# A change to a kernel

A Trainium2 kernel in raw Bass. Each change is traced through the code before it is run; then its result is given, and at the end why.

## The inputs

From the reference program:

~~~python
D_MODEL = 1024
BATCH = 1
SEQ = 512
DEPTH = 2
HEAD_DIM = 64
A_HEADS = 8
A_KV_HEADS = 2
B_GROUPS = ((128, 1), (512, 4), (2048, 16))
B_HEADS_PER_GROUP = 4
B_HEADS = len(B_GROUPS) * B_HEADS_PER_GROUP
GRID_W = 64
ROPE_THETA = 10000.0
Q_BLOCK = 128
N_EXPERTS = 16
N_GROUPS = 4
EXPERTS_PER_GROUP = N_EXPERTS // N_GROUPS
TOP_K = 2
D_EXPERT = 256
LN_EPS = 1e-5
RMS_EPS = 1e-6
DN_ALPHA = (2.0 * DEPTH) ** 0.25
DN_BETA = (8.0 * DEPTH) ** -0.25
A_Q = A_HEADS * HEAD_DIM
A_KV = A_KV_HEADS * HEAD_DIM
B_W = B_HEADS * HEAD_DIM
B_OUT = B_HEADS_PER_GROUP * HEAD_DIM
N_IN = A_Q + 2 * A_KV + 3 * B_W + 2 * D_MODEL
IN_SPLITS = (A_Q, A_Q + A_KV, A_Q + 2 * A_KV, A_Q + 2 * A_KV + B_W,
             A_Q + 2 * A_KV + 2 * B_W, A_Q + 2 * A_KV + 3 * B_W)
EPS = 1e-6
D_FF = 4 * D_MODEL
N_EVEN = (DEPTH + 1) // 2
N_ODD = DEPTH // 2
CHUNK = 128
BLOCK_Q = 128
REL_BUCKETS = 32
REL_MAX_DIST = 128
N_BIAS_HEADS = 8
SSD_D_INNER = D_MODEL
SSD_HEAD_DIM = 64
SSD_GROUPS = 4
def setup_inputs(seed=0):
    out = dict(first_inputs(seed))
    for name, value in second_inputs(seed + 1).items():
        if name != "x":
            out[name + "_2"] = value
    return out
def setup_inputs(seed=0):
    import zlib
    import numpy as np
    out = dict(_drawn_inputs(seed))
    spreads = {}
    factors = {'b_ada': 3.191,
     'q_norm_g': 8.0,
     'k_norm_g': 21.918,
     'router_bias': 2.669,
     'e_conv_b_2': 5.899,
     'e_D_2': 16.072,
     'o_sinks_2': 8.0}
    for name, (base, spread) in spreads.items():
        noise = np.random.default_rng([zlib.crc32(name.encode()), seed]).standard_normal(out[name].shape)
        drawn = base * np.exp(spread * noise) if base else spread * noise
        out[name] = jnp.asarray(drawn.astype(out[name].dtype))
    for name, factor in factors.items():
        out[name] = (out[name] * factor).astype(out[name].dtype)
    return out
~~~

## The kernel

This version passes the check below. Parts that the changes do not touch are left out, as marked.

~~~python
import itertools
import math
from contextlib import ExitStack, contextmanager
import numpy as np
import concourse.bass as bass
from concourse import mybir
F32 = mybir.dt.float32
F32R = mybir.dt.float32r
ALU = mybir.AluOpType
ACT = mybir.ActivationFunctionType
AX = mybir.AxisListType.X
P = 128
S = 512
NT = S // P
D = 1024
KD = D // P
DEPTH = 2
HD = 64
# ... lines 19 to 37 left out
class Link:
    def __init__(self, eng, sem):
        self.eng, self.sem, self.n, self.base = eng, sem, 0, 0
    def __call__(self, ins):
        self.n += 1
        ins.then_inc(self.sem, 1)
        self.eng.wait_ge(self.sem, self.base + self.n)
@contextmanager
def stage(nc, names):
    nc.reset_free_semaphores(sorted(nc.free_semaphores))
    with ExitStack() as c:
        sems = [c.enter_context(nc.semaphore(fresh(n))) for n in names.split()]
        with nc.Block() as block:
            yield (block, *sems)
        nums = sorted(s.num for s in sems)
# ... lines 53 to 68 left out
def warm_up(k, pe, bank, n=12):
    for _ in range(n):
        pe.matmul(k.ps[:, bank, 0:P], k.ident[:], k.ident[:], start=True, stop=True)
class Weights:
    NAMES = "half0_landed half1_landed high_done low_done half_read"
    def __init__(self, k, sems):
        self.k = k
        self.landed, (self.high, self.low, self.read) = sems[0:2], sems[2:5]
    def load(self, sp, u, i, pairs):
        sp.wait_ge(self.low, 2 * u + i + 1)
        for dst, src in pairs:
# ... lines 80 to 86 left out
    def split_low(self, pool, u, i, words=HALF):
        pool.wait_ge(self.high, 2 * u + i + 1)
        self.k.nc.gpsimd.tensor_tensor(self.k.parts[1][:, i, 0:words], self.k.ring[:, i, 0:words],
                                       self.k.parts[0][:, i, 0:words].bitcast(F32), ALU.subtract).then_inc(self.low, 1)
# ... lines 91 to 169 left out
        self.ps = c.enter_context(nc.psum_tensor("ps", [P, 8, 512], F32))
# ... lines 171 to 199 left out
def start_up(k, x_source, w, sums):
    nc, A = k.nc, k.A
    with ExitStack() as c:
        craw = c.enter_context(nc.sbuf_tensor(fresh("craw"), [P, 2, KD], F32))
        slots = c.enter_context(nc.sbuf_tensor(fresh("first_slots"), [P, 4, KD, 512], F32))
        acc = c.enter_context(nc.sbuf_tensor(fresh("first_acc"), [P, 4, 512], F32))
        block, in_landed, x_landed, *landed, cond_done, acc_done, stored, step = c.enter_context(
            stage(nc, "in_landed x_landed w0 w1 w2 w3 cond_done acc_done stored step"))
        @block.sync
        def _(sp):
# ... lines 210 to 215 left out
            for i in range(4):
                sp.wait_ge(acc_done, i + 1)
                sp.dma_start(sums[:, 512 * i:512 * (i + 1)], acc[:, i, :]).then_inc(stored, 16)
            sp.wait_ge(stored, 64)
# ... lines 220 to 225 left out
        def _(dve):
# ... lines 227 to 229 left out
            for i in range(4):
# ... lines 231 to 233 left out
                for q in range(1, KD):
                    ins = V.scalar_tensor_tensor(a, slots[:, i, q, :], k.cond[:, 0, q:q + 1], a, ALU.mult, ALU.add)
                    if q < KD - 1:
                        link(ins)
                ins.then_inc(acc_done, 1)
class SideModulation:
    NAMES = "side0_landed side1_landed side0_stored side1_stored side_sum side_step"
    def __init__(self, k, c, sems, which, w, dst):
        self.k, self.which, self.w, self.dst = k, which, w, dst
        self.landed, self.stored, (self.sum, self.step) = sems[0:2], sems[2:4], sems[4:6]
        self.slots = c.enter_context(k.nc.sbuf_tensor(fresh("side_slots"), [P, 2, KD, P], F32))
        self.acc = c.enter_context(k.nc.sbuf_tensor(fresh("side_acc"), [P, 2, P], F32))
    def start(self, dve):
        dve.nop().then_inc(self.sum, 2)
        for i in range(2):
            dve.nop().then_inc(self.stored[i], 16)
# ... lines 250 to 252 left out
    def work(self, dve, s, i, round_):
        V, slot = self.k.nc.vector, self.slots[:, i]
# ... lines 255 to 257 left out
        dve.wait_ge(self.stored[i], 16 * round_ + 16)
        V.tensor_reduce(self.acc[:, i, :], slot.rearrange("p k n -> p n k"), AX, ALU.add).then_inc(self.sum, 1)
    def store(self, eng, s, i):
        eng.wait_ge(self.sum, s + 3)
        eng.dma_start(self.dst(s, i), self.acc[:, i, :]).then_inc(self.stored[i], 16)
    def end(self, eng, n):
        for i in range(2):
            eng.wait_ge(self.stored[i], 16 * (n // 2) + 16)
class SideColumns:
    NAMES = "cols0_landed cols1_landed cols0_stored cols1_stored cols_sum cols_step"
    def __init__(self, k, c, sems, which, width=SIDE):
        self.k, self.which, self.width = k, which, width
        self.landed, self.stored, (self.sum, self.step) = sems[0:2], sems[2:4], sems[4:6]
        self.slots = c.enter_context(k.nc.sbuf_tensor(fresh("cols_slots"), [P, 2, KD, width], F32))
        self.acc = c.enter_context(k.nc.sbuf_tensor(fresh("cols_acc"), [P, 2, width], F32))
    def start(self, dve):
        dve.nop().then_inc(self.sum, 2)
        for i in range(2):
            dve.nop().then_inc(self.stored[i], 16)
    def load(self, sp, s, i, src):
        sp.wait_ge(self.sum, s + 1)
        sp.dma_start(self.slots[:, i], src).then_inc(self.landed[i], 16)
    def work(self, dve, s, i, round_):
        V, slot, acc, cond = self.k.nc.vector, self.slots[:, i], self.acc[:, i, :], self.k.cond[:, self.which, :]
        dve.wait_ge(self.landed[i], 16 * round_ + 16)
        dve.wait_ge(self.stored[i], 16 * round_ + 16)
        V.tensor_scalar(acc, slot[:, 0, :], cond[:, 0:1], None, ALU.mult).then_inc(self.step, 1)
        for q in range(1, KD):
            dve.wait_ge(self.step, 7 * s + q)
            ins = V.scalar_tensor_tensor(acc, slot[:, q, :], cond[:, q:q + 1], acc, ALU.mult, ALU.add)
            ins.then_inc(self.sum if q == KD - 1 else self.step, 1)
    def store(self, eng, s, i, dst):
        eng.wait_ge(self.sum, s + 3)
        eng.dma_start(dst, self.acc[:, i, :]).then_inc(self.stored[i], 16)
    def end(self, eng, n):
        for i in range(2):
            eng.wait_ge(self.stored[i], 16 * (n // 2) + 16)
class ModulationTail:
    NAMES = "b_landed sums_landed ones_done b_done sum_done mod_done"
    def __init__(self, k, c, sems, sums, b, n, out, plus_one, gains):
        sb = lambda n_, s: c.enter_context(k.nc.sbuf_tensor(fresh(n_), s, F32))
        self.k, self.sums, self.b, self.n, self.out, self.plus_one, self.gains = k, sums, b, n, out, plus_one, gains
        self.b_landed, self.landed, self.ones_done, self.b_done, self.sum_done, self.mod_done = sems
        self.acc, self.raw, self.ones, self.bcol = sb("sums", [P, n, P]), sb("braw", [n + 16, P]), sb("ones_m", [P, 1]), sb("bcol", [P, n + 16])
        self.nr = n + (16 if gains is not None else 0)
    def load(self, sp):
        n = self.n
        sp.dma_start(self.acc[:], self.sums).then_inc(self.landed, 16)
        sp.dma_start(self.raw[0:n, :], self.b.rearrange("(j p) -> j p", p=P)).then_inc(self.b_landed, 16)
        if self.gains is not None:
            sp.dma_start(self.raw[n:n + 16, :], self.gains.rearrange("g (k p) -> (g k) p", p=P)).then_inc(self.b_landed, 16)
        sp.wait_ge(self.landed, 16)
    def add_up(self, pe):
        k, nr = self.k, self.nr
        pe.wait_ge(self.b_landed, 16 if self.gains is None else 32)
        pe.transpose(k.ps[:, 7, 0:nr], self.raw[0:nr, :], k.ident[0:nr, 0:nr]).then_inc(self.b_done, 1)
        pe.wait_ge(self.landed, 16)
        pe.wait_ge(self.ones_done, 1)
        for j in range(self.n):
            mm = pe.matmul(k.ps[:, 6, j:j + 1], self.acc[:, j, :], self.ones[:], start=True, stop=True)
        mm.then_inc(self.sum_done, 1)
    def start(self, dve):
        self.k.nc.vector.memset(self.ones[:], 1.0).then_inc(self.ones_done, 1)
    def finish(self, dve, link):
        V, k, n, nr, bcol, out = self.k.nc.vector, self.k, self.n, self.nr, self.bcol, self.out
        dve.wait_ge(self.b_done, 1)
        link(V.tensor_copy(bcol[:, 0:nr], k.ps[:, 7, 0:nr]))
        for a in self.plus_one:
            link(V.tensor_scalar(bcol[:, a:a + KD], bcol[:, a:a + KD], 1.0, None, ALU.add))
        dve.wait_ge(self.sum_done, 1)
        link(V.tensor_tensor(out[:, 0:n], k.ps[:, 6, 0:n], bcol[:, 0:n], ALU.add))
        if self.gains is not None:
            link(V.tensor_tensor(out[:, 8:24], out[:, 8:24], bcol[:, n:n + 16], ALU.mult))
        dve.nop().then_inc(self.mod_done, 1)
def norm_to_hT(k, out, rms, eps, scale, shift, affine=None, store=None, src=None, mod=None):
    nc = k.nc
    src = k.x if src is None else src
    rounds = 1 if affine is None or store is not None else 2
    with ExitStack() as c:
        sb = lambda n, s: c.enter_context(nc.sbuf_tensor(fresh(n), s, F32))
        xn = k.ring[:].rearrange("p b n -> p (b n)").rearrange("p (t d) -> p t d", t=NT)
# ... lines 339 to 346 stand in the diff
        def _(sp):
            if tail is not None:
                tail.load(sp)
            if affine is not None:
                for i in range(2):
                    sp.dma_start(gb[:, i, :], bcast(affine[i], 0, P)).then_inc(gb_landed, 16)
                sp.wait_ge(gb_landed, 32)
            if store is not None:
                for t in range(NT):
                    sp.wait_ge(x_done, t + 1)
                    sp.dma_start(store[t], src[:, t, :]).then_inc(stored, 16)
                sp.wait_ge(stored, 16 * NT)
        @block.vector
        def _(dve):
            link = Link(dve, step)
            V = nc.vector
            def statistics(r, t):
                V.bn_stats(st[:, t, 0, :], src[:, t, 0:512])
                link(V.bn_stats(st[:, t, 1, :], src[:, t, 512:D]))
                link(V.bn_aggr(mv[:, t, :], st[:, t, :, :].rearrange("p a b -> p (a b)")))
                v = tmp[:, r, t:t + 1]
                var = mv[:, t, 1:2]
                if rms:
                    link(V.tensor_tensor(v, mv[:, t, 0:1], mv[:, t, 0:1], ALU.mult))
                    link(V.tensor_tensor(v, v, var, ALU.add))
                    var = v
                V.tensor_scalar(v, var, eps, None, ALU.add).then_inc(var_done, 1)
            def invert(r, t):
                dve.wait_ge(root_done, r * NT + t + 1)
                f = rstd[:, r, t:t + 1]
                if rms:
                    V.reciprocal(f, f).then_inc(factors, 1)
                else:
                    link(V.reciprocal(f, f))
                    V.scalar_tensor_tensor(nb[:, r, t:t + 1], mv[:, t, 0:1], -1.0, f, ALU.mult, ALU.mult).then_inc(factors, 1)
            def affine_rows(t):
                dve.wait_ge(normed, t + 1)
                x = src[:, t, :]
                link(V.tensor_tensor(x, x, gb[:, 0, :], ALU.mult))
                ins = V.tensor_tensor(x, x, gb[:, 1, :], ALU.add)
                if store is not None:
                    ins.then_inc(x_done, 1)
                else:
                    link(ins)
            if tail is not None:
                tail.start(dve)
            for r in range(rounds):
                for t in range(NT):
                    if r == 1:
                        affine_rows(t)
                    statistics(r, t)
                    if t >= 1:
                        invert(r, t - 1)
                invert(r, NT - 1)
                if r == 0 and affine is not None:
                    dve.wait_ge(gb_landed, 32)
            if store is not None:
                for t in range(NT):
                    affine_rows(t)
# ... lines 406 to 423 stand in the diff
                act.wait_ge(factors, r * NT + t + 1)
                dst = xn[:, t, :] if r == rounds - 1 and store is None else src[:, t, :]
                if rms:
                    ins = nc.scalar.activation(dst, src[:, t, :], ACT.Copy, scale=rstd[:, r, t:t + 1])
                else:
                    ins = nc.scalar.activation(dst, src[:, t, :], ACT.Identity, scale=rstd[:, r, t:t + 1], bias=nb[:, r, t:t + 1])
                ins.then_inc(normed, 1)
            for r in range(rounds):
                for t in range(NT):
                    act.wait_ge(var_done, r * NT + t + 1)
                    nc.scalar.activation(rstd[:, r, t:t + 1], tmp[:, r, t:t + 1], ACT.Sqrt).then_inc(root_done, 1)
                    if t >= 1:
                        normalise(r, t - 1)
                normalise(r, NT - 1)
# ... lines 438 to 456 stand in the diff
        def _(pe):
            if store is None:
                def transposes(t, qs):
                    pe.wait_ge(normed, (rounds - 1) * NT + t + 1)
                    for q in qs:
                        mm = pe.transpose(k.ps[:, q, t * P:(t + 1) * P], xn[:, t, q * P:(q + 1) * P], k.ident[:])
                        if t == NT - 1:
                            mm.then_inc(t_done, 1)
                if tail is None:
                    for t in range(NT):
                        transposes(t, range(KD))
                else:
                    for t in range(NT):
                        if t == 2:
                            tail.add_up(pe)
                        transposes(t, range(6))
                    pe.wait_ge(tail.mod_done, 1)
                    for t in range(NT):
                        transposes(t, (6, 7))
def in_projection(k, w, hT, T, w_side, side_out):
    nc = k.nc
    plan = [(0, 512, "qa"), (512, 512, "kva v0")] + [(C_QKD + 512 * i, 512, "qkd") for i in range(3)] + [(C_VD + 256, 512, "vc")]
    plan += [(C_GATE + 512 * i, 512, "gate") for i in range(4)]
    with ExitStack() as c:
        v0c = T["v0c"]
        block, *sems, free_act, free_dve, step = c.enter_context(
            stage(nc, f"{Weights.NAMES} {SideModulation.NAMES} free_act free_dve step"))
        W = Weights(k, sems[0:5])
        side = SideModulation(k, c, sems[5:], 0, lambda s, i: w_side(s), lambda s, i: side_out(s))
        ST = 6 * KD
        side_tiles = lambda u: range(ST * u // len(plan), ST * (u + 1) // len(plan))
        @block.sync
        def _(sp):
            for u, (c0, n, kind) in enumerate(plan):
                for i in range(2):
                    if kind in ("qkd", "gate"):
                        W.load(sp, u, i, [(W.raw(i, KD, 256), w[:, :, c0 + 256 * i:c0 + 256 * (i + 1)])])
                    elif kind == "kva v0":
                        v, ks = W.raw(i, KD // 2, n), slice(4 * i, 4 * i + 4)
                        W.load(sp, u, i, [(v[:, :, 0:256], w[:, ks, c0:c0 + 256]), (v[:, :, 256:512], w[:, ks, C_VD:C_VD + 256])])
                    else:
                        W.load(sp, u, i, [(W.raw(i, KD // 2, n), w[:, 4 * i:4 * i + 4, c0:c0 + n])])
                for s in side_tiles(u):
                    side.load(sp, s, s % 2)
        @block.tensor
        def _(pe):
            W.start_read(pe)
            for u, (c0, n, kind) in enumerate(plan):
                if u >= 2:
                    pe.wait_ge(free_act, u - 1)
                    pe.wait_ge(free_dve, u - 1)
                if kind in ("qkd", "gate"):
                    feature_unit(k, pe, W, hT, u, u % 2)
                else:
                    token_unit(k, pe, W, hT, u, u % 2, n)
        @block.gpsimd
        def _(pool):
            W.start_low(pool)
            for u in range(len(plan)):
                for i in range(2):
                    W.split_low(pool, u, i)
        @block.scalar
        def _(act):
            for u in range(len(plan) + 1):
                if u < len(plan):
                    for i in range(2):
                        W.split_high(act, u, i, 16 * u + (32 if u else 16))
                v, kind, b = u - 1, plan[u - 1][2], (u - 1) % 2
                if u == 0:
                    for s in side_tiles(u):
                        side.store(act, s, s % 2)
                    continue
                W.done(act, v, 0 if kind == "qkd" else 1)
                for j in range(4 if kind == "gate" else 2):
                    p = k.ps[:, 4 * b + j, :]
                    if kind == "gate":
                        last = nc.scalar.activation(T["gates"][:, 4 * (v - 6) + j, :], p, ACT.Sigmoid)
                    elif kind == "qkd":
                        dst, p, mul = qkd_dst(T, 4 * (v - 2) + j, p)
                        last = nc.scalar.activation(dst, p, ACT.Copy, scale=mul)
# ... lines 537 to 582 left out
        dst, mul = T["q0T"][:, m, :], HD ** -0.5
    elif m < 6:
        dst, mul = T["qcT"][:, m - 2, :], HD ** -0.5
    elif m < 8:
        dst, mul = T["k0T"][:, m - 6, REACH:REACH + S], 1.0
    else:
        dst, mul = T["kcT"][:, m - 8, :], 1.0
    if m % 6 < 2:
        p = p.rearrange("p (r i) -> p i r", r=CLS)
        dst = dst.rearrange("p (i r) -> p i r", r=CLS)
    return dst, p, mul
def rope_qk(k, gq, gk, T, mod):
    nc = k.nc
    NH = A_HEADS + A_KV
    with ExitStack() as c:
# ... lines 598 to 606 left out
        block, in_landed, sq_done, ms_done, root_done, ro_done, t_done, out_a, step, *sems = c.enter_context(
            stage(nc, f"in_landed sq_done ms_done root_done ro_done t_done out_a step {ModulationTail.NAMES}"))
        tail = ModulationTail(k, c, sems, *mod)
# ... lines 610 to 617 left out
        def _(act):
# ... lines 619 to 623 left out
            nc.scalar.activation(ms[:], ms[:], ACT.Sqrt).then_inc(root_done, 1)
            for q in range(3, 6):
                act.wait_ge(t_done, q + 1)
# ... lines 627 to 631 left out
        def _(dve):
# ... lines 633 to 637 left out
            dve.wait_ge(root_done, 1)
# ... lines 639 to 641 left out
            for t in range(NT):
# ... lines 643 to 653 left out
                link(nc.vector.tensor_tensor(po[:, :, :, 0], po[:, :, :, 0], t1[:], ALU.subtract))
# ... lines 655 to 661 left out
            for q in range(3):
                dve.wait_ge(t_done, q + 1)
# ... lines 664 to 666 left out
        def _(pe):
            tail.add_up(pe)
            for t in range(NT):
                pe.wait_ge(ro_done, t + 1)
                for q in range(6):
                    src = ro[:, t, 2 * q:2 * q + 2, :] if q < 4 else k2[:, t, 2 * (q - 4):2 * (q - 4) + 2, :]
                    mm = pe.transpose(k.ps[:, q, t * P:(t + 1) * P], src.rearrange("p h d -> p (h d)"), k.ident[:])
                    if t == NT - 1:
                        mm.then_inc(t_done, 1)
def attention(k, units, loads=()):
    nc = k.nc
    with ExitStack() as c:
# ... lines 679 to 681 left out
        bank = (0, 1, 6, 7)
# ... lines 683 to 686 left out
        block, s_ready, max_done, exp_done, t_ready, t_out, o_ready, o_out, step, moved = c.enter_context(
            stage(nc, "s_ready max_done exp_done t_ready t_out o_ready o_out step moved"))
# ... lines 689 to 724 left out
        def _(act):
            for i in range(N):
# ... lines 727 to 731 left out
                src = k.ps[:, bank[i % 4], 0:W(i)] if u.get("bias") is None else sc[:, i % 2, 0:W(i)]
                l = u["l"] if u.get("l") is not None else ls[:, i % 4:i % 4 + 1]
                if u.get("sink") is not None:
                    nc.scalar.activation(es[:, i % 4:i % 4 + 1], u["sink"], ACT.Exp, bias=nm[:, i % 4:i % 4 + 1])
                nc.scalar.activation(pr[:, i % 4, 0:W(i)], src, ACT.Exp, bias=nm[:, i % 4:i % 4 + 1],
                                     accum_out=l).then_inc(exp_done, 1)
        @block.vector
        def _(dve):
            link = Link(dve, step)
            for ahead in range(N + 3):
                i = ahead
                if i < N:
# ... lines 744 to 749 left out
                    if u.get("bias") is None:
                        nc.vector.tensor_reduce(n, s, AX, ALU.max, negate=True).then_inc(max_done, 1)
                    else:
# ... lines 753 to 755 left out
                        link(nc.vector.tensor_tensor_reduce(sc[:, i % 2, 0:W(i)], s, u["bias"], 1.0, 2 * NEG, ALU.add, ALU.max, m))
# ... lines 757 to 780 left out
def combine_groups(k, T, rows):
# ... lines 782 to 784 left out
    with ExitStack() as c:
        sb = lambda n, s: c.enter_context(nc.sbuf_tensor(fresh(n), s, F32))
        U0 = sb("U0c", [P, CLS, BG, HD + 2])
        M = sb("Mx", [P, 16])
# ... lines 789 to 791 left out
        block, moved, f_in, f_done, ob_done, t_done, out_act, step, row_done, row_out = c.enter_context(
            stage(nc, "moved f_in f_done ob_done t_done out_act step row_done row_out"))
        U = [U0[:].rearrange("p t h d -> p (t h) d"), T["U1"][:].rearrange("p t h d -> p (t h) d"),
# ... lines 795 to 802 left out
        def _(dve):
# ... lines 804 to 810 left out
            for g in range(3):
                ins = nc.vector.tensor_tensor(f[:, g, :], U[g][:, :, HD + 1], M[:], ALU.subtract)
            ins.then_inc(f_in, 1)
# ... lines 814 to 825 left out
            for q in range(6):
                dve.wait_ge(out_act, q + 1)
                link(nc.vector.tensor_tensor(T["oT"][1][:, q, :], k.ps[:, q, :], T["oT"][0][:, q, :].bitcast(F32), ALU.subtract))
        @block.scalar
        def _(act):
            act.wait_ge(f_in, 1)
            nc.scalar.activation(f[:], f[:], ACT.Exp).then_inc(f_done, 1)
            for q in range(6):
                act.wait_ge(t_done, q + 1)
# ... lines 835 to 837 left out
        def _(pe):
# ... lines 839 to 845 left out
            for q in range(4):
                for t in range(NT):
                    mm = pe.transpose(k.ps[:, q, t * P:(t + 1) * P], T["oa"][:, t, q * P:(q + 1) * P], k.ident[:])
                mm.then_inc(t_done, 1)
            pe.wait_ge(ob_done, 1)
            for q in range(2):
# ... lines 852 to 854 left out
                mm.then_inc(t_done, 1)
def branches(k, wa, wb, wo, T, grow, w_side, side_out):
    nc = k.nc
    with ExitStack() as c:
        tmp = c.enter_context(nc.sbuf_tensor(fresh("tmp_b"), [P, 2, 2, S], F32))
        mT = pair_of(nc, c, "merged", [P, KD, S])
        block, *sems, pair_out, merged, res_out, step = c.enter_context(
            stage(nc, f"{Weights.NAMES} {SideColumns.NAMES} pair_out merged res_out step"))
        W = Weights(k, sems[0:5])
        side = SideColumns(k, c, sems[5:], 1)
# ... lines 865 to 909 left out
        def _(dve):
# ... lines 911 to 913 left out
            for m in range(KD):
# ... lines 915 to 922 left out
                V.tensor_tensor(mT[1][:, m, :], t1, mT[0][:, m, :].bitcast(F32), ALU.subtract).then_inc(merged, 1)
# ... lines 924 to 946 left out
def moe(k, l, hT, wg, wu, wd, grow):
    nc = k.nc
    G = N_EXP // EPG
    U = BlockUnits()
    with ExitStack() as c:
# ... lines 952 to 954 left out
        rb, before = sb("rb", [P, N_EXP]), sb("before_sb", [P, 4, 4])
# ... lines 956 to 968 left out
        xb, ex = sb("x_block", [P, 2, D]), sb("x_exact", [P, KD, P])
# ... lines 970 to 983 left out
        (block, in_landed, pk_landed, w_split, ones_done, logit, score, score_t, mask_done, ranked, rows_done, of_done,
         raw0, raw1, raw2, raw3, x0_landed, x1_landed, high, low_dve, low_pool, unit_read, t_done, ex_done, xs_done,
         sg_done, act_done, at_done, ah_done, al_done, y_done, y0_stored, y1_stored, step) = c.enter_context(
            stage(nc, "in_landed pk_landed w_split ones_done logit score score_t mask_done ranked rows_done of_done "
                      "raw0 raw1 raw2 raw3 x0_landed x1_landed high low_dve low_pool unit_read t_done ex_done xs_done "
# ... lines 989 to 997 left out
        def _(sp):
# ... lines 999 to 1010 left out
            def x_rows(b):
                if b >= 2:
                    sp.wait_ge(t_done, b - 1)
# ... lines 1014 to 1034 left out
        def _(pool):
# ... lines 1036 to 1039 left out
            for b in range(NB):
# ... lines 1041 to 1044 left out
                nc.gpsimd.tensor_tensor(part(1, s), raw(s), part(0, s).bitcast(F32), ALU.subtract).then_inc(low_pool, 1)
# ... lines 1046 to 1054 left out
        def _(pe):
# ... lines 1056 to 1072 left out
            def to_features(b):
# ... lines 1074 to 1079 left out
                mm.then_inc(t_done, 1)
# ... lines 1081 to 1128 left out
        def _(act):
# ... lines 1130 to 1135 left out
            def exact(b):
                act.wait_ge(t_done, b + 1)
                if b >= 1:
                    act.wait_ge(xs_done, b)
                for q in range(KD):
                    last = nc.scalar.activation(ex[:, q, :], k.ps[:, 2 + q // 4, (q % 4) * P:(q % 4 + 1) * P], ACT.Identity,
                                                scale=pk[:, 1, q:q + 1], bias=pk[:, 0, q:q + 1])
# ... lines 1143 to 1148 left out
            exact(0)
            for b in range(NB + 1):
                v = b - 1
                if b + 1 < NB:
                    exact(b + 1)
# ... lines 1154 to 1173 left out
        def _(dve):
# ... lines 1175 to 1179 left out
            V.tensor_tensor(wp[1][:], wr[:], wp[0][:].bitcast(F32), ALU.subtract).then_inc(w_split, 1)
# ... lines 1181 to 1213 left out
            fit = ex[0:1].rearrange("p k n -> p (k n)")[:, 0:NB * N_EXP].rearrange("p (b e) -> p b e", e=N_EXP)
# ... lines 1215 to 1223 left out
            link(V.tensor_tensor(pick[:, 0, :], total[:], pick[:, 1, :], ALU.subtract))
# ... lines 1225 to 1227 left out
            link(V.tensor_tensor(mask, mask, slot[:], ALU.subtract))
# ... lines 1229 to 1232 left out
            def split_low(s):
# ... lines 1234 to 1236 left out
                V.tensor_tensor(part(1, s), raw(s), part(0, s).bitcast(F32), ALU.subtract).then_inc(low_dve, 1)
            def split_x(b):
# ... lines 1239 to 1242 left out
                link(V.tensor_copy(hi[:], ex[:]))
                V.tensor_tensor(lo[:], ex[:], hi[:].bitcast(F32), ALU.subtract).then_inc(xs_done, 1)
# ... lines 1245 to 1252 left out
            for b in range(NB + 1):
# ... lines 1254 to 1259 left out
                if v >= 0:
                    dve.wait_ge(ah_done, v + 1)
                    hi, lo = (aT[v % 2][a][:].rearrange("p f n -> p (f n)") for a in range(2))
                    V.tensor_tensor(lo, k.ps[:, 4, 256 * (v % 2):256 * (v % 2 + 1)], hi.bitcast(F32), ALU.subtract).then_inc(al_done, 1)
# ... lines 1264 to 1275 left out
def first_layer(k, l, last_store):
# ... lines 1277 to 1279 left out
    with ExitStack() as c:
        sb = lambda n, s: c.enter_context(nc.sbuf_tensor(fresh(n), s, F32))
        g1, g2 = sb("g1row", [P, D]), sb("g2row", [P, D])
        with ExitStack() as m:
            sm = lambda n, s: m.enter_context(nc.sbuf_tensor(fresh(n), s, F32))
            T = {"gates": sm("gates", [P, 16, S])}
            with ExitStack() as q:
# ... lines 1287 to 1300 left out
                with ExitStack() as b:
                    with ExitStack() as r:
# ... lines 1303 to 1306 left out
                        band, cls = (b.enter_context(nc.sbuf_tensor(fresh(n), s, F32)) for n, s in (("band", [P, 3, BG, 256]), ("cls", [P, 2, BG, P])))
# ... lines 1308 to 1315 left out
        with ExitStack() as m:
            hT = pair_of(nc, m, "hT", [P, KD, S])
            norm_to_hT(k, hT, False, LN_EPS, k.mod[:, 32:40], k.mod[:, 24:32], affine=(A["ln1_g"][l], A["ln1_b"][l]))
            ex = lambda ap, kp: ap.rearrange("l e (p k) n -> l e p k n", k=kp)[l]
            moe(k, l, hT, ex(A["w_exp_gate"], KD), ex(A["w_exp_up"], KD), ex(A["w_exp_down"], 2), g2)
# ... lines 1321 to 1330 left out
def dilated_units(T, band, cls):
    units = []
    for t in range(NT):
        for h in range(BG):
            p0, u = 64 * (h % 2), T["U0"][:, t, h, :]
            units.append(dict(q=T["q0T"][p0:p0 + 64, h // 2, t * P:(t + 1) * P],
                              k=T["k0T"][p0:p0 + 64, h // 2, t * P:t * P + 256],
                              bias=band[:, 0 if t == 0 else 2 if t == NT - 1 else 1, h, :],
                              v=[T["v0"][:, t + j, h * HD:(h + 1) * HD] for j in range(2)],
                              out=u[:, 0:HD], l=u[:, HD:HD + 1], m=u[:, HD + 1:HD + 2]))
            for g in range(2):
                u = T[f"U{g + 1}"][:, t, h, :]
                i = 2 * g + h // 2
                units.append(dict(q=T["qcT"][p0:p0 + 64, i, t * P:(t + 1) * P], k=T["kcT"][p0:p0 + 64, i, t * P:(t + 1) * P],
                                  bias=cls[:, g, h, :], v=[T["vc"][:, t, (4 * g + h) * HD:(4 * g + h + 1) * HD]],
# ... lines 1346 to 1352 left out
def project(k, w, hT, plan, loads=(), side_of=None):
    nc = k.nc
    N = len(plan)
    with ExitStack() as c:
        block, *sems, free_act, free_dve, moved = c.enter_context(
            stage(nc, Weights.NAMES + (f" {SideColumns.NAMES}" if side_of is not None else "") + " free_act free_dve moved"))
        W = Weights(k, sems[0:5])
        side = SideColumns(k, c, sems[5:], 1) if side_of is not None else None
# ... lines 1361 to 1400 left out
        def _(act):
            for u in range(N + 1):
# ... lines 1403 to 1405 left out
                if u >= 1:
                    _c, n, major, f, dst = plan[u - 1]
                    W.done(act, u - 1, 1)
                    for j in range(4 if f == "silu" else 1 if major == "few" else 2):
# ... lines 1410 to 1412 left out
                        else:
                            last = nc.scalar.activation(dst[j], src, ACT.Copy, scale=f)
# ... lines 1415 to 1438 left out
def out_projection(k, w, src, kt, y, first):
    nc = k.nc
    with stage(nc, Weights.NAMES + " y_done spare") as (block, *sems, y_done, _s):
        W = Weights(k, sems)
# ... lines 1443 to 1477 left out
def mlp(k, w1, w2, hT, y, side_of=None):
    nc = k.nc
    with ExitStack() as c:
        hid = pair_of(nc, c, "hid", [P, KD, S])
        ex = c.enter_context(nc.sbuf_tensor(fresh("hid_exact"), [P, 4, S], F32))
        block, *sems, free_dve, hid_done, step = c.enter_context(
            stage(nc, Weights.NAMES + (f" {SideColumns.NAMES}" if side_of is not None else "") + " free_dve hid_done step"))
        W = Weights(k, sems[0:5])
        C = 4
        side = SideColumns(k, c, sems[5:], 1, 192) if side_of is not None else None
# ... lines 1488 to 1527 left out
        def _(dve):
# ... lines 1529 to 1534 left out
            with dve.Fori(0, C) as ch:
                link.n, link.base = 1, 32 * ch
                for j in range(2):
                    if side is not None:
                        side.work(dve, 4 * ch + j, j, 2 * ch)
                    for m in range(4):
                        W.done(dve, 4 * ch + j, m // 2)
                        q, e = 4 * j + m, ex[:, m, :]
# ... lines 1543 to 1547 left out
                        V.tensor_tensor(hid[1][:, q, :], e, hid[0][:, q, :].bitcast(F32), ALU.subtract).then_inc(hid_done, 1)
# ... lines 1549 to 1557 left out
def add_normed(k, y, gate, mod, store=None):
    nc = k.nc
    with ExitStack() as c:
        sb = lambda n, s: c.enter_context(nc.sbuf_tensor(fresh(n), s, F32))
        st, mv, ms = sb("stats_y", [P, NT, 2, 6]), sb("mv_y", [P, NT, 2]), sb("ms_y", [P, NT])
        block, row_done, var_done, root_done, x_done, stored, step, *sems = c.enter_context(
            stage(nc, "row_done var_done root_done x_done stored step" + (f" {ModulationTail.NAMES}" if mod is not None else "")))
        tail = ModulationTail(k, c, sems, *mod) if mod is not None else None
# ... lines 1566 to 1575 left out
        def _(sp):
            if tail is not None:
                tail.load(sp)
            if store is not None:
                for t in range(NT):
                    sp.wait_ge(x_done, t + 1)
                    sp.dma_start(store[:, t, :], k.x[:, t, :]).then_inc(stored, 16)
                sp.wait_ge(stored, 16 * NT)
        @block.scalar
        def _(act):
            act.wait_ge(var_done, 1)
            nc.scalar.activation(ms[:], ms[:], ACT.Sqrt).then_inc(root_done, 1)
        @block.vector
        def _(dve):
# ... lines 1590 to 1599 left out
            nc.vector.tensor_scalar(ms[:], ms[:], RMS_EPS, None, ALU.add).then_inc(var_done, 1)
            dve.wait_ge(root_done, 1)
            link(nc.vector.reciprocal(ms[:], ms[:]))
            for t in range(NT):
# ... lines 1604 to 1606 left out
                nc.vector.tensor_tensor(k.x[:, t, :], k.x[:, t, :], y[:, t, :], ALU.add).then_inc(x_done, 1)
            if tail is not None:
                tail.finish(dve, link)
            dve.wait_ge(x_done, NT)
def relative_bias(k, mod, x_source):
# ... lines 1612 to 1615 left out
    with ExitStack() as c:
# ... lines 1617 to 1619 left out
        block, in_landed, neg_done, row_done, row_out, moved, x_landed, step, *sems = c.enter_context(
            stage(nc, f"in_landed neg_done row_done row_out moved x_landed step {ModulationTail.NAMES}"))
        tail = ModulationTail(k, c, sems, *mod)
# ... lines 1623 to 1654 left out
def bias_loads(k, bias, a):
    out = []
    for h in range(8):
        at = h * P * BIAS_W + P - 1
        out.append((bias[:, h, :], k.scratch[at:at + P * (BIAS_W - 1)].rearrange("(p n) -> p n", n=BIAS_W - 1)[:, a:512]))
    return out
def convolution(k, xbc, T):
    nc = k.nc
    A = k.A
    with ExitStack() as c:
# ... lines 1665 to 1667 left out
        block, in_landed, wt_done, w_out, dt_t, dt_out, first_tap, conv_done, silu_done, t_done, t_out, step = c.enter_context(
            stage(nc, "in_landed wt_done w_out dt_t dt_out first_tap conv_done silu_done t_done t_out step"))
# ... lines 1670 to 1689 left out
        def _(act):
            def token_major(q):
                act.wait_ge(t_done, q + 1)
                dst = T["xh"][:, :, q * P:(q + 1) * P] if q < 8 else T["Bt"][:, :, q - 8, :]
                nc.scalar.copy(dst, k.ps[:, 1 + q % 2, :].rearrange("p (t n) -> p t n", t=NT)).then_inc(t_out, 1)
            def tap(q):
                if q >= 3:
                    act.wait_ge(silu_done, q - 2)
                nc.scalar.activation(cv[:, q % 3, :], xbc[:, q, 0:S], ACT.Identity, scale=w[:, q:q + 1], bias=w[:, 64 + q:65 + q]).then_inc(first_tap, 1)
# ... lines 1699 to 1714 left out
        def _(pe):
# ... lines 1716 to 1720 left out
            for q in range(12):
# ... lines 1722 to 1726 left out
                mm.then_inc(t_done, 1)
def ssd(k, xbc, T):
# ... lines 1729 to 1731 left out
    with ExitStack() as c:
# ... lines 1733 to 1767 left out
        def _(act):
# ... lines 1769 to 1771 left out
            nc.scalar.activation(e[:], e[:], ACT.Exp, scale=-1.0).then_inc(exp1, 1)
# ... lines 1773 to 1776 left out
            for i, (ch, g) in enumerate(units):
                act.wait_ge(seg_done, i + 1)
                for r in range(R):
                    h = g * R + r
                    last = nc.scalar.activation(seg[:, i % 2, r, :], seg[:, i % 2, r, :], ACT.Exp, bias=nacs[:, ch, h:h + 1])
# ... lines 1782 to 1818 left out
        def _(dve):
# ... lines 1820 to 1848 left out
            link(V.tensor_tensor(dte[:], etot[:], cs[:], ALU.subtract))
# ... lines 1850 to 1903 left out
def column_of(k, row, n, out, factor=1.0):
    nc = k.nc
    with ExitStack() as c:
        raw = c.enter_context(nc.sbuf_tensor(fresh("rraw"), [max(n, 2), P], F32))
        block, landed, t_done, col_out = c.enter_context(stage(nc, "landed t_done col_out"))
# ... lines 1909 to 1913 left out
        def _(pe):
            pe.wait_ge(landed, 16)
            pe.transpose(k.ps[:, 0, 0:n], raw[0:n, :], k.ident[0:n, 0:n]).then_inc(t_done, 1)
        @block.vector
        def _(dve):
            dve.wait_ge(t_done, 1)
            nc.vector.tensor_scalar(out[:, 0:n], k.ps[:, 0, 0:n], factor, None, ALU.mult).then_inc(col_out, 1)
            dve.wait_ge(col_out, 1)
def diff_attention(k, qT, kT, v, bias, lam, lam_init, y):
    nc = k.nc
    with ExitStack() as c:
# ... lines 1925 to 1933 left out
        block, in_landed, ld_done, ld_exp, s_ready, max_done, exp_done, p_ready, t_ready, t_out, o_ready, o_out, step = c.enter_context(
            stage(nc, "in_landed ld_done ld_exp s_ready max_done exp_done p_ready t_ready t_out o_ready o_out step"))
# ... lines 1936 to 1972 left out
        def _(act):
            act.wait_ge(ld_done, 1)
            nc.scalar.activation(ld[:], ld[:], ACT.Exp).then_inc(ld_exp, 1)
            for i in range(N + 2):
                if i < N:
# ... lines 1978 to 1980 left out
                    for m in range(2):
                        last = nc.scalar.activation(pr[:, i % 2, m, 0:W(i)], sc[:, i % 2, m, 0:W(i)], ACT.Exp,
                                                    bias=nm[:, i % 2, m:m + 1], accum_out=ls[:, i % 2, m:m + 1])
# ... lines 1984 to 1997 left out
        def _(dve):
# ... lines 1999 to 2005 left out
            link(V.tensor_tensor(nlam[:], ld[:, 1:2], ld[:, 0:1], ALU.subtract))
            link(V.tensor_scalar(nlam[:], nlam[:], -lam_init, None, ALU.add))
            for i in range(N + 1):
                if i < N:
                    h, t = units[i]
                    b = bias[:, h, 512 - W(i):512]
# ... lines 2012 to 2028 left out
def head_norm_T(k, y, nh, width, mult, scale, out):
    nc = k.nc
    idle = k.ring[:].rearrange("p b n -> p (b n)")[:, 0:NT * D].rearrange("p (t n) -> p t n", t=NT)
    with ExitStack() as c:
        ms = c.enter_context(nc.sbuf_tensor(fresh("ms_h"), [P, NT, nh], F32))
        block, sq_done, ms_done, root_done, y_done, t_done, out_act, step = c.enter_context(
            stage(nc, "sq_done ms_done root_done y_done t_done out_act step"))
        nt = nh * width // P
        @block.scalar
        def _(act):
# ... lines 2039 to 2041 left out
            nc.scalar.activation(ms[:], ms[:], ACT.Sqrt).then_inc(root_done, 1)
            for q in range(nt):
                act.wait_ge(t_done, q + 1)
                if scale is None:
                    nc.scalar.copy(out[0][:, q, :], k.ps[:, q, :]).then_inc(out_act, 1)
                else:
                    nc.scalar.activation(out[0][:, q, :], k.ps[:, q, :], ACT.Copy, scale=scale).then_inc(out_act, 1)
            act.wait_ge(out_act, nt)
        @block.vector
        def _(dve):
# ... lines 2052 to 2057 left out
            dve.wait_ge(root_done, 1)
# ... lines 2059 to 2065 left out
            for q in range(nt):
                dve.wait_ge(out_act, q + 1)
                low, high = out[1][:, q, :], out[0][:, q, :].bitcast(F32)
                if scale is None:
                    link(V.tensor_tensor(low, k.ps[:, q, :], high, ALU.subtract))
                else:
                    link(V.scalar_tensor_tensor(low, k.ps[:, q, :], scale, high, ALU.mult, ALU.subtract))
        @block.tensor
        def _(pe):
            for t in range(NT):
                pe.wait_ge(y_done, t + 1)
                for q in range(nt):
                    mm = pe.transpose(k.ps[:, q, t * P:(t + 1) * P], y[:, t, q * P:(q + 1) * P], k.ident[:])
                    if t == NT - 1:
                        mm.then_inc(t_done, 1)
def transposed(k, src, nt, out, low=None):
    nc = k.nc
    with stage(nc, "t_done out_act out_dve") as (block, t_done, out_act, out_dve):
        @block.tensor
        def _(pe):
            for q in range(nt):
                for t in range(NT):
                    mm = pe.transpose(k.ps[:, q, t * P:(t + 1) * P], src(t, q), k.ident[:])
                mm.then_inc(t_done, 1)
        @block.scalar
        def _(act):
            for q in range(nt):
                act.wait_ge(t_done, q + 1)
# ... lines 2094 to 2096 left out
        def _(dve):
            if low is not None:
                for q in range(nt):
                    dve.wait_ge(out_act, q + 1)
                    nc.vector.tensor_tensor(low[:, q, :], k.ps[:, q, :], out[:, q, :].bitcast(F32), ALU.subtract).then_inc(out_dve, 1)
                dve.wait_ge(out_dve, nt)
def even_mixer(k, h, hT, y, side_of):
# ... lines 2104 to 2106 left out
    with ExitStack() as m:
# ... lines 2108 to 2110 left out
        with ExitStack() as c:
# ... lines 2112 to 2116 left out
            bias = sb("bias", [P, 8, 512])
            project(k, w, hT, plan, loads=bias_loads(k, bias, 0), side_of=[side_of[0][:, :, 0:12 * SIDE], side_of[1][:, 0:12 * SIDE]])
            diff_attention(k, qT, kT, v, bias, A["e_lambda_2"][0], lam_init, yd)
# ... lines 2120 to 2144 left out
def retention_inputs(k, T):
# ... lines 2146 to 2149 left out
    with ExitStack() as c:
# ... lines 2151 to 2155 left out
        block, in_landed, ro_done, t_done, out_act, x_done, step = c.enter_context(
            stage(nc, "in_landed ro_done t_done out_act x_done step"))
# ... lines 2158 to 2163 left out
        def _(dve):
# ... lines 2165 to 2167 left out
            for i, n in enumerate(("rq", "rk")):
                for t in range(NT):
# ... lines 2170 to 2173 left out
                    link(V.tensor_tensor(o[:, :, 0, :], o[:, :, 0, :], tt, ALU.subtract))
# ... lines 2175 to 2178 left out
            for h in range(H):
                dve.wait_ge(out_act, h + 1)
                nc.vector.tensor_tensor(T["QxT"][:, h, :].rearrange("p (t l) -> p t l", t=NT), k.ps[:, h, :].rearrange("p (t l) -> p t l", t=NT),
                                        bcast(xi[:, h, :], 1, NT), ALU.mult).then_inc(x_done, 1)
                kz = T["rk"][:].rearrange("p t (h d) -> p t h d", h=H)[:, :, h, :]
                link(V.tensor_scalar(kz, ro[1][:, :, h].rearrange("p t e j -> p t (e j)"), zeta[:, h:h + 1], None, ALU.mult))
            dve.wait_ge(x_done, H)
        @block.scalar
        def _(act):
            for q in range(2 * H):
                act.wait_ge(t_done, q + 1)
# ... lines 2190 to 2192 left out
        def _(pe):
            for i in range(2):
                for t in range(NT):
                    pe.wait_ge(ro_done, NT * i + t + 1)
                    for h in range(H):
                        mm = pe.transpose(k.ps[:, 4 * i + h, t * P:(t + 1) * P], ro[i][:, t, h].rearrange("p e j -> p (e j)"), k.ident[:])
                        if t == NT - 1:
                            mm.then_inc(t_done, 1)
# ... lines 2201 to 2208 left out
        block, in_landed, front, s_done, back, y_out, st_done, step = c.enter_context(
            stage(nc, "in_landed front s_done back y_out st_done step"))
# ... lines 2211 to 2267 left out
        block, in_landed, done = c.enter_context(stage(nc, "in_landed done"))
# ... lines 2269 to 2278 left out
def odd_mixer(k, h, hT, y, side_of):
# ... lines 2280 to 2282 left out
    with ExitStack() as m:
# ... lines 2284 to 2305 left out
        with ExitStack() as c:
# ... lines 2307 to 2313 left out
            for h in range(8):
                p0, g = 64 * (h % 2), h // 4
                for t in range(NT):
                    a = max(0, t - 1)
                    units.append(dict(q=sqT[p0:p0 + 64, h // 2, t * P:(t + 1) * P], k=kT[p0:p0 + 64, g, a * P:(t + 1) * P],
                                      bias=sw[:, h, 0 if t else P:256], sink=sink[:, h:h + 1],
# ... lines 2320 to 2389 left out
~~~

## The check

Each version is built for the chip and then run in the instruction-level simulator with its race detector on. The run must end, and the outputs must be finite and agree with the reference within bounds. A version can fail by a data race, a semaphore race, a deadlock, NaN or inf, wrong values, a read of memory that it has not written, or a refusal by the build. The simulator fills memory that was never written with NaN and refuses most reads of bytes that still belong to an earlier tile. The race detector takes semaphore waits and drains, with what follows from them, as order. Queue order serves between TensorE's matmuls and transposes, except in the row-tile case below; on another engine it does not order a compute instruction's write after an earlier compute instruction's read, whatever the distance. It also counts as data races, when nothing orders them, two engines on one PSUM bank and 32-partition quadrant, reads included; two matmuls from different row tiles of one tiling mode into one bank and quadrant; and two Pool instructions in which different Q7 cores both read or both write the same 16 partitions, the cores being counted from each operand's start partition. A wait on an engine's compute instruction covers its earlier compute instructions. Most reads of SBUF or PSUM bytes last written under another tensor's name are refused, padding included.

## Change 1, to the kernel above

~~~diff
--- before.py
+++ after.py
@@ -339,8 +339,8 @@
         ex, st, mv = sb("exact", [P, 4, S]), sb("stats", [P, NT, 2, 6]), sb("mv", [P, NT, 2])
         tmp, rstd, nb = (sb(n, [P, rounds, NT]) for n in ("var", "rstd", "neg_mean"))
         gb = sb("gb", [P, 2, D]) if affine is not None else None
-        names = "gb_landed var_done root_done factors normed t_done high_out exact out_pool stored x_done step"
-        block, gb_landed, var_done, root_done, factors, normed, t_done, high_out, exact, out_pool, stored, x_done, step, *sems = c.enter_context(
+        names = "gb_landed var_done root_done factors normed t_done high_out exact exact_act low_odd out_pool stored x_done step"
+        block, gb_landed, var_done, root_done, factors, normed, t_done, high_out, exact, exact_act, low_odd, out_pool, stored, x_done, step, *sems = c.enter_context(
             stage(nc, names if mod is None else f"{names} {ModulationTail.NAMES}"))
         tail = ModulationTail(k, c, sems, *mod) if mod is not None else None
         @block.sync
@@ -406,18 +406,16 @@
                 return
             if tail is not None:
                 tail.finish(dve, link)
-            for q in range(KD):
-                dve.wait_ge(high_out, q + 1)
-                if q >= 4 and q % 2 == 0:
+            for q in range(0, KD, 2):
+                dve.wait_ge(t_done, q + 1)
+                if q >= 4:
                     dve.wait_ge(out_pool, q // 2 - 1)
-                ins = V.tensor_scalar(ex[:, q % 4, :], k.ps[:, q, :], scale[:, q:q + 1],
-                                      shift[:, q:q + 1] if shift is not None else None,
-                                      ALU.mult, ALU.add if shift is not None else ALU.bypass)
-                if q % 2 == 0:
-                    ins.then_inc(exact, 1)
-                else:
-                    link(ins)
-                    link(V.tensor_tensor(out[1][:, q, :], ex[:, q % 4, :], out[0][:, q, :].bitcast(F32), ALU.subtract))
+                V.tensor_scalar(ex[:, q % 4, :], k.ps[:, q, :], scale[:, q:q + 1],
+                                shift[:, q:q + 1] if shift is not None else None,
+                                ALU.mult, ALU.add if shift is not None else ALU.bypass).then_inc(exact, 1)
+                dve.wait_ge(exact_act, q // 2 + 1)
+                V.tensor_tensor(out[1][:, q + 1, :], ex[:, (q + 1) % 4, :], out[0][:, q + 1, :].bitcast(F32), ALU.subtract).then_inc(low_odd, 1)
+            dve.wait_ge(low_odd, KD // 2)
         @block.scalar
         def _(act):
             def normalise(r, t):
@@ -438,19 +436,24 @@
             if tail is not None:
                 act.wait_ge(tail.mod_done, 1)
             if store is None:
+                def scaled(dst, q):
+                    if shift is not None:
+                        return nc.scalar.activation(dst, k.ps[:, q, :], ACT.Identity, scale=scale[:, q:q + 1], bias=shift[:, q:q + 1])
+                    return nc.scalar.activation(dst, k.ps[:, q, :], ACT.Copy, scale=scale[:, q:q + 1])
                 for q in range(KD):
                     act.wait_ge(t_done, q + 1)
-                    if shift is not None:
-                        ins = nc.scalar.activation(out[0][:, q, :], k.ps[:, q, :], ACT.Identity, scale=scale[:, q:q + 1], bias=shift[:, q:q + 1])
-                    else:
-                        ins = nc.scalar.activation(out[0][:, q, :], k.ps[:, q, :], ACT.Copy, scale=scale[:, q:q + 1])
-                    ins.then_inc(high_out, 1)
+                    scaled(out[0][:, q, :], q).then_inc(high_out, 1)
+                    if q % 2:
+                        if q >= 4:
+                            act.wait_ge(low_odd, q // 2 - 1)
+                        scaled(ex[:, q % 4, :], q).then_inc(exact_act, 1)
                 act.wait_ge(high_out, KD)
         @block.gpsimd
         def _(pool):
             if store is None:
                 for q in range(0, KD, 2):
                     pool.wait_ge(exact, q // 2 + 1)
+                    pool.wait_ge(high_out, q + 1)
                     nc.gpsimd.tensor_tensor(out[1][:, q, :], ex[:, q % 4, :], out[0][:, q, :].bitcast(F32), ALU.subtract).then_inc(out_pool, 1)
                 pool.wait_ge(out_pool, KD // 2)
         @block.tensor
~~~

### Trace

1. The hunks, in order.
 - Hunk 1 adds the semaphores `exact_act` and `low_odd` to `names` and to the unpacking of `stage` in `norm_to_hT`, in the same position in both.
 - Hunk 2 rewrites the DVE tail. The loop now runs over even q, reads PSUM bank q, writes `ex[:, q % 4, :]`, and subtracts for q + 1 into `out[1][:, q + 1, :]`. It waits on `t_done`, `out_pool`, `exact_act` and `low_odd`; the wait on `high_out` and the two `link` calls are gone.
 - Hunk 3 adds `scaled` on ACT, which for every q writes `out[0][:, q, :]` from bank q, and for odd q also writes `ex[:, q % 4, :]` from bank q.
 - Hunk 4 adds `pool.wait_ge(high_out, q + 1)` on Pool before its subtraction.

2. Semaphore supply. `names` now holds 14 names plus `step`, 15 in all, and with the tail 6 more, so 21. `moe` takes 34 in one stage. `*sems` still receives exactly the six tail names, because both added names sit before `step` in both lists. This closes.

3. Can the engines wait in a circle?
 - q = 0: DVE waits `t_done` >= 1, writes `ex` slot 0, `exact` = 1, then waits `exact_act` >= 1.
 - ACT at q = 0 gives `high_out` = 1. At q = 1 it waits `t_done` >= 2, gives `high_out` = 2, and makes `exact_act` = 1 with no wait on DVE, since q < 4.
 - DVE subtracts for 1, `low_odd` = 1. Pool has `exact` 1 and `high_out` 1, giving `out_pool` = 1.
 - Middle trip, q = 4: DVE waits `out_pool` >= 1, met. ACT at q = 5 waits `low_odd` >= 1, met by the first trip.
 - Last trip, q = 6: DVE waits `out_pool` >= 2, given by Pool's q = 2. ACT at q = 7 waits `low_odd` >= 2, given by DVE's trip q = 2. DVE then waits `exact_act` >= 4, and ACT raises it at 1, 3, 5, 7. The closing waits are `low_odd` >= 4, `out_pool` >= 4 and `high_out` >= 8, all reached.
 PE waits on none of these counts, and `tail.finish` raises the `mod_done` that it needs before the loop. No cycle exists.

4. Slots of `ex`. Even q uses slots 0, 2, 0, 2, written by DVE and read by Pool. At q = 4 slot 0 is rewritten after `out_pool` >= 1, so Pool's read for q = 0 has completed. At q = 6 slot 2 waits `out_pool` >= 2, which covers q = 2. Odd q uses slots 1, 3, 1, 3, written by ACT and read by DVE. At q = 5 slot 1 waits `low_odd` >= 1, covering DVE's read for q = 1; at q = 7 slot 3 waits `low_odd` >= 2, covering q = 3. Both reuses are ordered.

5. Reads of `out[0]`. DVE's subtraction for q + 1 reads `out[0][:, q + 1, :]`, and its only wait is `exact_act` >= q // 2 + 1. ACT issues the high write for q + 1 before the `exact_act` instruction, and a wait on an engine's compute instruction covers its earlier compute instructions. Pool's read of `out[0][:, q, :]` once followed from DVE waiting on `high_out`; the new Pool wait replaces it. Both are ordered.

6. Values. For odd q the exact value comes from ACT with the same scale and bias as the high part; `activation` computes scale * in + bias in fp32, by Copy or Identity. The high part is the same expression written to the rounded tensor, so high + low still carries the product. For even q, DVE computes mult then add as before. Operands are legal: ACT and DVE may read PSUM and write SBUF, and Pool touches only SBUF. No value fault is visible.

7. PSUM banks. Which order separates DVE's and ACT's reads of one bank? Before the change DVE had `dve.wait_ge(high_out, q + 1)`, so DVE's read of bank q came after ACT's completed. Now, for q = 0:
 - DVE: `dve.wait_ge(t_done, q + 1)` with value 1, then `V.tensor_scalar(ex[:, q % 4, :], k.ps[:, q, :], ...)`, a read of bank 0 on all 128 partitions.
 - ACT: `act.wait_ge(t_done, q + 1)` with value 1, then `scaled(out[0][:, q, :], q)`, a read of bank 0 on all 128 partitions.
 Could another wait order them? DVE's program before the read holds `tail.finish` and its earlier waits, none on `high_out`; `normed` or `root_done` waits concern ACT work before this loop. ACT's wait before its own read, `act.wait_ge(tail.mod_done, 1)`, is raised before DVE's read, so it does not say the read is over. `exact` is waited on only by Pool. Nothing runs from ACT's read to DVE's or back.
 The Trainium skill's PSUM page says that any two of the engines on one bank and quadrant at once collide, a ScalarE read with a VectorE read included, and that colliding readers mostly get wrong data. The check counts exactly this as a data race, reads included.

8. The later even banks. At q = 2, DVE has waited `exact_act` >= 1, which covers ACT's reads only through bank 1; ACT's read of bank 2 may run beside DVE's. At q = 4 the wait `out_pool` >= 1 follows from `high_out` >= 1, and `exact_act` >= 2 covers ACT through bank 3, not bank 4. At q = 6, `exact_act` >= 3 reaches bank 5, not bank 6. So banks 0, 2, 4 and 6 all lack order. The odd banks are clean: only ACT reads them, twice on its own queue.

9. Is the path taken? The loop runs where `store` is None, and `first_layer` calls `norm_to_hT` with `affine` and no `store`, so at least that call reaches it.

10. Ranking. Counts, slot reuse, `out[0]` reads and values close. The missing order between the two reads of bank 0, at the first trip, depends on no schedule and comes before any output is compared. The forecast is a data race reported as a PSUM bank conflict between the Vector and Scalar engines in `norm_to_hT`.

Verdict before the run: it fails with a data race (chance of passing: 3 in 100).

### Result

The version failed with a data race.

~~~text
PsumBankConflict: PSUM bank conflict (core 0): Activation READ(ps) and the earlier DVE READ(ps) both use PSUM bank 0, partitions 0-31, and nothing orders them: the earlier instruction is DVE instruction #61 and engine Activation is only synchronized with DVE instructions through #60.
Prior Instruction I-247 : DVE TensorScalarPtr wait:S[t_done_43]>=1 out=[dt.float32@exact_32_set:[[2048, 128], [1, 512]]] in=[dt.float32@ps_set:[[4096, 128], [1, 512]], dt.float32@mod_3_set+8:[[48, 128], [1, 1]], dt.float32@mod_3_set:[[48, 128], [1, 1]]] op0=AluOpType.mult reverse0=False op1=AluOpType.add reverse1=False apply_transpose=False is_tensor_scalar_addr=False is_scalar_tensor_tensor=False is_tensor_tensor_scan=False negate_second_output=False  update:S[exact_45]++1
Current Instruction I-285 : ACT Activation wait:S[t_done_43]>=1 out=[dt.float32r@hT_hi_30_set:[[4096, 128], [1, 512]]] in=[dt.float32@ps_set:[[4096, 128], [1, 512]], dt.float32@mod_3_set:[[48, 128], [1, 1]], dt.float32@mod_3_set+8:[[48, 128], [1, 1]], 0] func=ActivationFunctionType.Identity  update:S[high_out_44]++1
~~~

## Trying a fix

Step 7 found this fault: DVE instruction #61 (I-247) and ACT's I-285 both read bank 0 after only `t_done` >= 1, and ACT is synchronized with DVE only through #60. Step 8 extends it to banks 2, 4 and 6; a loop wait on `high_out` covers all four.

~~~diff
--- before.py
+++ after.py
@@ -408,5 +408,5 @@
                 tail.finish(dve, link)
             for q in range(0, KD, 2):
-                dve.wait_ge(t_done, q + 1)
+                dve.wait_ge(high_out, q + 1)
                 if q >= 4:
                     dve.wait_ge(out_pool, q // 2 - 1)
~~~

`high_out` >= q + 1 puts DVE's read of each even bank after ACT's, and through ACT's `t_done` wait after the transposes. For a cycle, the last trip counts most: `high_out` >= 7 needs ACT past q = 5, which needs only `low_odd` >= 1 from trip 0. ACT's q = 7 needs `low_odd` >= 2 from trip 2. No semaphore is added, and odd exact values stay on ACT. A second fault hidden behind the first is the remaining, small risk. Chance of passing: 94 in 100.

The patched version passed the check.

The run confirms that this one wait leaves no race, deadlock or wrong value in the check; the patched version was not run on a chip. It cures the fault. It gives up the overlap of DVE's and ACT's reads of the even banks, and keeps the odd exact values on ACT. The loop line serves banks 0, 2, 4 and 6, so no printed place is left to mend.

## Why change 1 failed

The rule that decides is in the check's text: two engines on one PSUM bank and quadrant need an order between them, reads included. Before the change `dve.wait_ge(high_out, q + 1)` supplied it, since ACT raises `high_out` with its own read of bank q, and for even q ACT does not return to that bank in this loop.

The trace in hindsight. The forecast was right, and steps 7 and 8 decided it. Step 1 names a hunk 4, but the diff has three hunks; the third holds both the ACT and the Pool changes. Step 2 is false in two counts. It says "14 names plus `step`, 15 in all" and "so 21"; `names` holds 14 including `step`, so 20 with the tail's six. It also says "`moe` takes 34 in one stage"; the unpacking gives 33 semaphores besides `block`. Supply still closes, 20 being below 33.

The failing run settles bank 0 alone. Step 8's banks 2, 4 and 6 lack order by the same code, but no run shows them; the patched version orders them too. Step 9's printed call scales by `k.mod[:, 32:40]`, while the message shows `mod_3_set+8`, so the failure likely came in another call, whose lines are left out.

To carry over. When a change moves an engine's wait from a peer's completion to the producer's, check whether that peer also accesses the same PSUM bank and quadrant and whether another wait still orders the two, because two engines' reads of one bank and quadrant need an order too.
